# A change to a kernel

A Trainium2 kernel in raw Bass. Each change is traced through the code before it is run; then its result is given, and at the end why.

## The inputs

From the reference program:

~~~python
D_MODEL = 1024
BATCH = 1
SEQ = 256
DEPTH = 4
DEC_BATCH = 8
DEC_SEQ = 16
PAST_LEN = 128
CHUNK = 64
N_META = 16
N_MIXERS = 3
N_A = (DEPTH + N_MIXERS - 1) // N_MIXERS
N_B = (DEPTH + N_MIXERS - 2) // N_MIXERS
N_C = DEPTH // N_MIXERS
N_HEADS = 16
N_KV_HEADS = 4
HEAD_DIM = D_MODEL // N_HEADS
GROUP = N_HEADS // N_KV_HEADS
IDX_HEADS = 8
IDX_DIM = 64
TOP_K_MAX = 256
Q_BLOCK = 128
NEG_INF = -1e30
N_BUCKETS = 32
MAX_DISTANCE = 128
D_RNN = D_MODEL
LRU_BLOCKS = 4
LRU_BLOCK = D_RNN // LRU_BLOCKS
CONV_B = 4
LRU_C = 8.0
CONV_C = 3
D_FF = -(-8 * D_MODEL // (3 * 256)) * 256
RMS_EPS = 1e-6
kernel_name = "hybrid_dsa_rglru_shortconv_stream_step"
~~~

The reference program's inputs, by name, type and shape:

~~~text
x_prompt: float32 [1, 256, 1024]
x_sample: float32 [8, 16, 1024]
cache_k: float32 [2, 8, 128, 4, 64]
cache_v: float32 [2, 8, 128, 4, 64]
cache_kidx: float32 [2, 8, 128, 64]
state_h: float32 [1, 8, 1024]
state_conv_b: float32 [1, 8, 3, 1024]
state_conv_c: float32 [1, 8, 2, 1024]
meta_tokens: float32 [16, 1024]
rel_bias: float32 [32, 16]
norm_mix: float32 [4, 1024]
norm_ffn: float32 [4, 1024]
norm_final: float32 [1024]
a_wq: float32 [2, 1024, 1024]
a_wk: float32 [2, 1024, 256]
a_wv: float32 [2, 1024, 256]
a_wo: float32 [2, 1024, 1024]
a_wiq: float32 [2, 1024, 512]
a_wik: float32 [2, 1024, 64]
a_wiw: float32 [2, 1024, 8]
b_wy: float32 [1, 1024, 1024]
b_by: float32 [1, 1024]
b_wx: float32 [1, 1024, 1024]
b_bx: float32 [1, 1024]
b_conv_w: float32 [1, 4, 1024]
b_conv_b: float32 [1, 1024]
b_wr: float32 [1, 4, 256, 256]
b_br: float32 [1, 1024]
b_wi: float32 [1, 4, 256, 256]
b_bi: float32 [1, 1024]
b_lam: float32 [1, 1024]
b_wo: float32 [1, 1024, 1024]
b_bo: float32 [1, 1024]
c_win: float32 [1, 1024, 3072]
c_conv_w: float32 [1, 3, 1024]
c_wo: float32 [1, 1024, 1024]
f_wg: float32 [4, 1024, 2816]
f_wu: float32 [4, 1024, 2816]
f_wd: float32 [4, 2816, 1024]
~~~

## The kernel

This version passes the check below. Parts that the changes do not touch are left out, as marked.

~~~python
from contextlib import ExitStack
import numpy as np
import concourse.bass as bass
from concourse import mybir
F32 = mybir.dt.float32
F32R = mybir.dt.float32r
BF16 = mybir.dt.bfloat16
ALU = mybir.AluOpType
ACT = mybir.ActivationFunctionType
D = 1024
CH = D // 128
META, SEQ = 16, 256
NP_TOK = META + SEQ
NB, NQ, PAST = 8, 16, 128
# ... lines 15 to 20 left out
CHUNK = 64
EPS = 1e-6
KEYS_S = PAST + NQ
KEYS_A = META + 2 * CHUNK
KEYS_B = NP_TOK
TOPK_P, TOPK_S = 64, 36
ROUNDS_P = TOPK_P // 8
PAD_S = -TOPK_S % 8
# ... lines 29 to 46 left out
    return k, sum(1 for kd, _ in REC[:k] if kd != "g")
# ... lines 48 to 51 left out
C_ID, C_DUP, C_D16, C_BSEL = 0, 128, 256, 272
NCONST = 280
# ... lines 54 to 56 left out
    runs = []
# ... lines 58 to 66 left out
LAYER_OF_A = [0, 3]
U_WO, U_WO_R = 17, 20
def core_groups(a):
    groups = []
    for gp in range(2):
        for t, r0 in ((0, 0), (0, 2), (1, 0), (1, 2)) if gp == 0 else ((0, 0), (1, 0), (0, 2), (1, 2)):
            groups.append([("prompt", gp, (t, gi, r)) for r in (r0, r0 + 1) for gi in range(2)])
        for half in range(2):
            groups.append([("sample", gp, 4 * half + b) for b in range(4)])
        if a == 0:
            groups.append([("meta", gp, 0)])
    return groups
GROUPS = [core_groups(a) for a in range(2)]
ITEMS = [[it for g in GROUPS[a] for it in g] for a in range(2)]
N_IT = [len(i) for i in ITEMS]
IB = [0, N_IT[0]]
# ... lines 83 to 90 stand in the diff
    at, k = [], 0
    for its in GROUPS[a]:
        kind, _, what = its[0]
        for s in range(len(its)):
            if kind == "meta" or (kind == "prompt" and what[0]):
                at.append((k, 0, True))
                k += 1
            else:
                at.append((k, s % 2, s % 2 == 1))
                k += s % 2
    return at, k
USE, N_USE = zip(*[turn_uses(a) for a in range(2)])
UB = [0, N_USE[0]]
# ... lines 104 to 112 stand in the diff
        for its in GROUPS[a]:
            kind, of, what = its[0]
            if of != gp:
                continue
            if kind == "prompt":
                og.append((k + what[0], what[2] == 2))
                k += 2 if what[0] and what[2] else 0
# ... lines 120 to 125 left out
LAG_NORM, LAG_TURN, LAG_COPY, LAG_PV, LAG_HI, LAG_LO = 1, 3, 4, 5, 6, 7
# ... lines 127 to 141 left out
def program(nc, w_all, x_t, params, consts, rel_t, st_b, st_h, st_c, ck_t, cki_t, cv,
            y_t, k_t, v_t, ki_t, h_o, cb_o, cc_o):
    ctx = ExitStack()
    with ctx:
        cursor = [nc.sbuf_base if not callable(nc.sbuf_base) else nc.sbuf_base()]
        cursor[0] = (cursor[0] + 63) // 64 * 64
        def at(name, shape, dt, offset):
            return nc.alloc_sbuf_tensor_at(name, shape, dt, offset=offset)
# ... lines 150 to 152 left out
        def sb(name, shape, dt=F32):
            t = at(name, shape, dt, cursor[0])
            cursor[0] += size(shape, dt)
            return t
        class Region:
            def __init__(self, start, nbytes):
                self.at, self.end = start, start + nbytes
            def sb(self, name, shape, dt=F32):
                t = at(name, shape, dt, self.at)
                self.at += size(shape, dt)
                assert self.at <= self.end, (name, self.at - self.end)
                return t
        def sem(name):
            return ctx.enter_context(nc.semaphore(name))
        x = sb("x", [128, CH, T])
        ra = cursor[0]
        a_hi, a_lo = sb("a_hi", [128, CH, T], F32R), sb("a_lo", [128, CH, T], F32R)
        rb = cursor[0]
        b_hi, b_lo = sb("b_hi", [128, CH, T], F32R), sb("b_lo", [128, CH, T], F32R)
        buf_bytes = cursor[0] - rb
        raw = sb("raw", [128, RING, 1024])
# ... lines 174 to 181 stand in the diff
        cst = sb("cst", [128, NCONST])
        ones = sb("ones", [128, 128])
        ident_b = sb("ident_b", [128, 128], BF16)
# ... lines 185 to 191 left out
        h0a = sb("h0a", [128, CH, NB])
        small = sb("small", [128, 12, CH])
        kiw = sb("kiw", [128, T])
# ... lines 195 to 201 stand in the diff
        rel_row = sb("rel_row", [16, RELW])
        rh = cursor[0]
# ... lines 204 to 225 stand in the diff
        qi_blk = R.sb("qi_blk", [128, NB, 128])
        kiz = R.sb("kiz", [128, 2, NP_TOK])
        NR = 4
        relu_p = [R.sb(f"relu_p{n}", [128, 2 * KEYS_A]) for n in range(NR)]
        relu_s = [R.sb(f"relu_s{n}", [128, KEYS_S]) for n in range(2)]
        w_blk = R.sb("w_blk", [128, NB, 128])
        w_exp = R.sb("w_exp", [128, 128])
        half_b, pt_bytes = CH * T * 2, 3 * 512 * 4
        assert pt_bytes <= half_b
        full_b = size([128, CH, T], F32)
        pt = [[at("pt00", [128, 3, 512], F32, rb + half_b), at("pt01", [128, 3, 512], F32, rb + full_b + half_b)],
              [at("pt10", [128, 3, 512], F32, ra), at("pt11", [128, 3, 512], F32, ra + pt_bytes)]]
        R = Region(rtemp, 4 * T * 4)
        NL = 5
        lg = [R.sb(f"lg{n}", [128, NP_TOK]) for n in range(NL)]
        nmx = R.sb("nmx", [128, 8])
        esum = R.sb("esum", [128, 8])
        rinv = R.sb("rinv", [128, 8])
        squared = [gate_s, up_s, silu_s, hid_s, sqsum, sq, std, rstd]
        yg = at("yg", [128, CH, T], F32, ra)
        R = Region(rh, hbytes)
# ... lines 247 to 255 left out
        R = Region(rh, hbytes)
# ... lines 257 to 261 left out
        bank = [ctx.enter_context(nc.psum_tensor(f"bank{n}", [128, 512], F32)) for n in range(8)]
# ... lines 263 to 266 left out
        unit_used = sem("unit_used")
# ... lines 268 to 272 left out
        ss_done = sem("ss_done")
        std_ready = sem("std_ready")
        rstd_ready = sem("rstd_ready")
        silu_ready = sem("silu_ready")
        hid_ready = sem("hid_ready")
        hid_hi = sem("hid_hi")
# ... lines 279 to 285 stand in the diff
        set_up = sem("set_up")
        consts_made = sem("consts_made")
        pool_set = sem("pool_set")
# ... lines 289 to 295 left out
        relu_done = sem("relu_done")
        summed = sem("summed")
        wsum_done = sem("wsum_done")
# ... lines 299 to 311 stand in the diff
        rows_set, tap_ready = sem("rows_set"), sem("tap_ready")
        xc_fed = sem("xc_fed")
        gate_out = sem("gate_out")
# ... lines 315 to 325 left out
        def width(item):
            kind, _, what = item
            return (KEYS_A, KEYS_B)[what[0]] if kind == "prompt" else KEYS_S if kind == "sample" else META
        def turned(item):
            kind, _, what = item
            if kind == "prompt":
                return [META, META + 128] if what[0] else [META]
            return [0]
        def dense_bank(a, k):
# ... lines 335 to 344 stand in the diff
            return CH * (n - 1) + m
        def out_bank(t0, m):
            return bank[4 + m] if m < 4 else bank[(t0 + 16 + m) % 4]
        def aff(i, k, c):
            return c if i is None else i * k + c
        C0 = [0, 0, 0, META]
# ... lines 351 to 368 left out
        def out_views(a, g, dst):
            kind, gp, what = GROUPS[a][g][0]
            ps = bank[6 + OUT[a][g][0] % 2]
            rows = [slice(0, 64), slice(64, 128)]
# ... lines 373 to 383 left out
        def backwards(v):
            n = v.shape[-1]
            return bass.AP(v.tensor, offset=v.offset + n - 1, ap=[list(v.ap[0]), [-1, n]])
        block = ctx.enter_context(nc.Block())
        @block.sync
        def _(sp):
            def load(i, u, k):
# ... lines 391 to 393 left out
                src = w_all[u] if i is None else w_all[bass.ds(i * k + u, 1)].rearrange("o p n -> (o p) n")
                sp.dma_start(raw[:, s, :], src).then_inc(raw_in[s], 16)
# ... lines 396 to 401 left out
            for dst, src in ((cst, consts), (stb, st_b), (sth, st_h), (stc, st_c)):
                sp.dma_start(dst[:], src).then_inc(in_small, 16)
# ... lines 404 to 411 left out
            def load_halves(w):
                for n in range(8):
# ... lines 414 to 416 left out
                    src = w_all[m:m + 2, :, c:c + 512].rearrange("o p n -> p o n")
                    sp.dma_start(raw[:, u % RING, :].rearrange("p (o n) -> p o n", o=2), src).then_inc(raw_in[u % RING], 16)
# ... lines 419 to 424 left out
            for m in (0, 4):
                sp.wait_ge(y_ready, m + 2)
                sp.dma_start(y_t[:, m:m + 2, :], yg[:, m:m + 2, META:T]).then_inc(y_out, 16)
            sp.wait_ge(y_out, 16 * 4)
        @block.gpsimd
        def _(pool):
            pool.memset(ones[:], 1.0).then_inc(pool_set, 1)
            pool.memset(eps_c[:], EPS).then_inc(pool_set, 1)
            def zeros_of_scores():
                for v in (w_blk, kiz, qi_blk):
                    pool.memset(v[:], 0.0).then_inc(zeroed, 1)
# ... lines 436 to 450 stand in the diff
                for pr in range(2):
                    pool.dma_start(bias_s[:, pr, :], bass.AP(scratch.tensor, offset=8 * pr * RELW + RELW - 1 - (REL - PAST) - (KEYS_S - 1),
                                   ap=[[RELW, 8], [1, NQ], [1, KEYS_S]])).then_inc(in_bias, 16)
                    pool.dma_start(bias_m[:, pr, :], bass.AP(scratch.tensor, offset=8 * pr * RELW + RELW - 1 - REL - (META - 1),
                                   ap=[[RELW, 8], [1, NQ], [1, META]])).then_inc(in_bias, 16)
                pool.dma_start(v_c[:], cv[a]).then_inc(in_bias, 16)
            def load_keys(a):
                pool.dma_start(ki_s[0:64, :, 0:PAST], cki_t[a]).then_inc(in_cache, 16)
                pool.dma_start(ki_s[64:128, :, 0:PAST], cki_t[a]).then_inc(in_cache, 16)
                for pr in range(2):
                    pool.dma_start(k_s[:, :, pr, 0:PAST], ck_t[a][:, pr]).then_inc(in_cache, 16)
            def squares(n, m, tile):
                if tile is not None:
                    pool.wait_ge(evacuated, tile + 1)
                if m == 0:
                    pool.wait_ge(ss_done, n)
                    pool.tensor_tensor(sqsum[:], x[:, m, :], x[:, m, :], ALU.mult).then_inc(acc_ready, 1)
                else:
                    pool.wait_ge(acc_ready, acc_count(n, m))
                    pool.tensor_tensor(sq[:], x[:, m, :], x[:, m, :], ALU.mult).then_inc(sq_ready, 1)
                    pool.wait_ge(sq_ready, acc_count(n, m) - n + 1)
                    pool.tensor_tensor(sqsum[:], sqsum[:], sq[:], ALU.add).then_inc(acc_ready, 1)
            def histories(rows, first, step_, width, n):
# ... lines 474 to 498 stand in the diff
                pool.wait_ge(in_small, 64)
                pool.tensor_copy(xe[:, :, XC_P:XCW].rearrange("p c (b w) -> p c b w", b=NB)[:, :, :, 0:3], stb[:]).then_inc(rows_set, 1)
                pool.wait_ge(rows_set, 2)
                def tap(m):
# ... lines 503 to 506 left out
                    pool.tensor_scalar(cv1[:, m % 2, 0:n], xe[:, m, 0:n], par[:, P_CW, m:m + 1], par[:, P_CB, m:m + 1],
                                       ALU.mult, ALU.add).then_inc(tap_ready, 1)
# ... lines 509 to 534 left out
            for v in few:
# ... lines 536 to 541 left out
                pool.tensor_copy(rel_row[:, RELW - c - n:RELW - c], rel_sb[:, b:b + 1].to_broadcast([16, n])).then_inc(pool_set, 1)
            pool.wait_ge(pool_set, 4 + len(runs))
            pool.dma_start(scratch, rel_row[:]).then_inc(rel_out, 16)
# ... lines 545 to 551 stand in the diff
                    if a:
                        pool.wait_ge(unit_used, UNIT0[l])
                        zeros_of_scores()
# ... lines 555 to 561 stand in the diff
                    for gi in range(2):
                        rows = slice(64 * gi, 64 * gi + 64)
                        pool.dma_start(k_t[a][rows, :, 0:NP_TOK], kz[rows, gi, :, :]).then_inc(out_sem, 16)
                    for pr in range(2):
# ... lines 566 to 572 stand in the diff
                if l == 2:
                    pool.wait_ge(conv_ready, 3 * CH)
                    pool.tensor_copy(hist_c[:], histories(ce, CC_P, CC_S, 2, 1 + NB)).then_inc(hist, 1)
# ... lines 576 to 584 left out
        def _(pe):
            def unit(i, u, k, blocks, rhs, c0, ps, first, last, fed_from=None, cols=128, done=True, half=None, after=None):
# ... lines 587 to 590 left out
                for n, (b, kc) in enumerate(blocks):
# ... lines 592 to 596 left out
                    mm = pe.matmul(out, wl, hi[:, kc, c0:T], start=False, stop=(last and n == len(blocks) - 1))
                    if done and n == len(blocks) - 1:
                        mm.then_inc(unit_used, 1)
                    elif half is not None and n == len(blocks) - 1:
                        mm.then_inc(half, 1)
# ... lines 602 to 607 left out
            def sum_squares(n):
# ... lines 609 to 612 left out
                pe.matmul(bank[4][:, 0:T], ones[:], sqsum[:], start=True, stop=True).then_inc(ss_done, 1)
# ... lines 614 to 636 left out
            def attention(l, a):
# ... lines 638 to 696 left out
                def values_by_token():
# ... lines 698 to 700 left out
                    for n in range(5):
                        for ch in range(2):
                            col = 256 * (n % 2) + 128 * ch
                            if n < 2:
                                src = v_f[:, ch, META + 128 * n:META + 128 * n + 128]
                            else:
                                src = v_p[:, ch, 4 * (n - 2):4 * (n - 2) + 4, :].rearrange("p b k -> p (b k)")
                            mm = pe.transpose(bank[5 + n // 2][:, col:col + 128], src, ident)
                    mm.then_inc(vt_done, 1)
# ... lines 710 to 717 left out
                def dense(k, b):
# ... lines 719 to 735 left out
                    mm = pe.matmul(out, wl, hi[:, kc, c0:T], start=False, stop=(kc == ends[1]))
                    if b == 7:
                        mm.then_inc(unit_used, 1)
                    elif k >= 4 and b == 3:
                        mm.then_inc(half_done, 1)
                def logits(n):
                    kind, gp, what = ITEMS[a][n]
                    keys = width(ITEMS[a][n])
                    if n < 2:
                        pe.wait_ge(evacuated, t0 + 12 + n)
                    else:
                        pe.wait_ge(lg_ready, IB[a] + n - 1)
# ... lines 748 to 755 stand in the diff
                        pe.wait_ge(evacuated, t0 + 9 + 4 * gp + 4)
                        pe.matmul(ps, sel_b[:, b, :], mask[2][:, 0:KEYS_S], start=True, stop=False)
                        mm = pe.matmul(ps, q_blk[:, gp, b, :], k_s[:, b, gp, :], start=False, stop=True)
                    else:
                        for gi in range(2):
                            mm = pe.matmul(ps, q_blk[:, gp, NB, :], kz[:, gi, gp, 0:META], start=(gi == 0), stop=(gi == 1))
                    mm.then_inc(lg_done, 1)
                def turn(n):
                    k, h, ends = USE[a][n]
                    g, s = GROUP_OF[a][n], slot_of(a, n)
                    if h == 0:
                        if k >= 2:
                            pe.wait_ge(pt_copied, UB[a] + k - 1)
# ... lines 769 to 779 stand in the diff
                        mm = pe.transpose(ps[:, 256:384], few[f % 2][:], ident)
                    if ends:
                        mm.then_inc(tr_done, 1)
                def values(g):
                    kind, gp, what = GROUPS[a][g][0]
# ... lines 785 to 814 stand in the diff
                    if n < N_IT[a]:
                        logits(n)
                    for k, b in DENSE[a][n]:
                        dense(k, b)
                    if 0 <= n - LAG_TURN < N_IT[a]:
                        turn(n - LAG_TURN)
                    for g, e in enumerate(LAST[a]):
                        if e + LAG_PV == n:
                            values(g)
                pe.wait_ge(o_ready, OB[a] + N_OUT[a])
                pe.wait_ge(lg_ready, IB[a] + N_IT[a])
# ... lines 826 to 876 left out
            for c in range(3):
                for n, v in enumerate((sqsum, gate_s)):
                    mm = pe.matmul(bank[4][:, 8 * c:8 * c + 8], v[:, META + 128 * c:META + 128 * c + 128], ones[:, 0:8],
# ... lines 880 to 886 left out
        def _(act):
# ... lines 888 to 929 left out
            def ffn(l):
# ... lines 931 to 934 left out
                with act.Fori(0, FCH // 2) as i:
                    for j in range(2):
# ... lines 937 to 941 left out
                        dst = h_hi[:, bass.ds(i * 2 + j, 1), c0:T].rearrange("p o t -> p (o t)")
# ... lines 943 to 946 left out
            def attention(l, a):
# ... lines 948 to 952 left out
                def relu(r):
                    act.wait_ge(sc_done, 20 * a + r + 1)
                    src = bank[6 + r % 2]
                    if r < 12:
# ... lines 957 to 959 left out
                        keys = 2 * KEYS_A if r < 4 else KEYS_B
                        dst = relu_p[s % NR][:, 0:keys]
                    else:
                        b = 8 * a + r - 12
                        if b >= 2:
                            act.wait_ge(wsum_done, b - 1)
                        keys = KEYS_S
                        dst = relu_s[b % 2][:]
                    nc.scalar.activation(dst, src[:, 0:keys], ACT.Relu).then_inc(relu_done, 1)
# ... lines 969 to 977 left out
                def exp(n):
                    keys = width(ITEMS[a][n])
                    act.wait_ge(lg_ready, IB[a] + n + 1)
                    b8 = n % 8
                    nc.scalar.activation(lg[n % NL][:, 0:keys], lg[n % NL][:, 0:keys], ACT.Exp, bias=nmx[:, b8:b8 + 1],
                                         scale=-1.0, accum_out=esum[:, b8:b8 + 1]).then_inc(ex_done, 1)
                def copies(n):
                    k = USE[a][n][0]
                    kind, gp, what = ITEMS[a][n]
                    g, s = GROUP_OF[a][n], slot_of(a, n)
                    p, ps = pt[gp][buffer_of(a, g)], bank[4 + k % 2]
# ... lines 989 to 1004 stand in the diff
                    act.wait_ge(pv_done, GB[a] + g + 1)
                    if g < 2:
                        act.wait_ge(out_sem, 16 * OUTS[l])
                    for src, dst in out_views(a, g, b_hi):
                        ins = nc.scalar.activation(dst, src, ACT.Copy)
                    ins.then_inc(o_hi, 1)
                start = [step_of(a, k, 0) for k in range(8)]
                for n in range(N_IT[a] + LAG_HI):
                    if 0 <= n - LAG_COPY < N_IT[a] and USE[a][n - LAG_COPY][2]:
                        copies(n - LAG_COPY)
                    for g, e in enumerate(LAST[a]):
# ... lines 1016 to 1023 left out
            def recurrent(l):
                u0, t0 = UNIT0[l], TILE0[l]
                c4, nc4 = par2[:, 2, :], par2[:, 3, :]
                def gelu(m):
                    act.wait_ge(evacuated, t0 + rec_unit("y", m)[1] + 1)
                    nc.scalar.activation(y_b[:, m, :], y_b[:, m, :], ACT.Gelu_apprx_tanh, bias=par[:, P_BY, m:m + 1]).then_inc(gelu_ready, 1)
                def biased(m):
                    act.wait_ge(evacuated, t0 + rec_unit("x", m)[1] + 1)
                    for v in (xe[:, m, 3:XC_P], xe[:, m, XC_P:XCW].rearrange("p (b w) -> p b w", b=NB)[:, :, 3:XC_S]):
                        nc.scalar.activation(v, v, ACT.Identity, bias=par[:, P_BX, m:m + 1]).then_inc(xb_ready, 1)
                def high(m):
                    act.wait_ge(conv_ready, m + 1)
                    nc.scalar.activation(b_hi[:, m, :], xc[:, m, :], ACT.Copy).then_inc(conv_hi, 1)
                def gate(w):
                    act.wait_ge(unit_used, u0 + rec_unit("g", w)[0] + 1)
# ... lines 1039 to 1112 left out
        def _(dve):
# ... lines 1114 to 1186 left out
            def attention(l, a):
# ... lines 1188 to 1200 left out
                def indexer_q(j):
# ... lines 1202 to 1205 left out
                    for par_, p in enumerate(rows):
                        c = 64 * par_ + NQ * j
                        ins = nc.vector.tensor_tensor(qi_blk[p, :, c:c + NQ], streams(ps[p, S0:T]), streams(rstd[p, S0:T]), ALU.mult)
# ... lines 1209 to 1212 left out
                for par_, p in enumerate(rows):
                    ins = nc.vector.tensor_copy(kiz[p, par_, :], bank[4][p, 0:NP_TOK])
                ins.then_inc(aux_ready, 1)
                for par_ in range(2):
                    ins = nc.vector.tensor_tensor(
# ... lines 1218 to 1227 left out
                diag = bass.AP(w_blk[:].tensor, offset=w_blk[:].offset, ap=[list(w_blk[:].ap[0]), [128 + NQ, NB], [1, NQ]])
# ... lines 1229 to 1234 left out
                def sums(r):
# ... lines 1236 to 1238 left out
                    keys = (KEYS_A, KEYS_B)[t]
                    w = work[t][:, 0:keys]
                    for n, h in enumerate(heads):
                        src = relu_p[s % NR][:, keys * n:keys * n + keys]
                        if h == 0:
                            ins = nc.vector.tensor_scalar(w, src, w_tok[:, t, 0:1], None, ALU.mult)
                        else:
                            ins = nc.vector.scalar_tensor_tensor(out=w, in0=src, scalar=w_tok[:, t, h:h + 1], in1=w,
# ... lines 1247 to 1249 left out
                    ins.then_inc(summed, 1)
# ... lines 1251 to 1257 left out
                def mask_made(t):
                    nc.vector.tensor_scalar(mask[t][:], work[t][:], TAKEN, MASKED, ALU.not_equal, ALU.mult).then_inc(masks, 1)
                def keys_out(k):
                    ps = done(5 + k)
                    if k == 0:
                        dve.wait_ge(zeroed, ZEROED * a + 4)
# ... lines 1264 to 1270 left out
                def queries(dst, src, r):
                    return nc.vector.scalar_tensor_tensor(out=dst, in0=src, scalar=HD ** -0.5, in1=r, op0=ALU.mult, op1=ALU.mult)
                def queries_out(m, ps):
                    if m == 0:
                        dve.wait_ge(zeroed, ZEROED * a + 5)
                    gp, r = m // 4, m % 4
                    queries(q_t[:, m, :], ps[:, META - c0:S0 - c0], rstd[:, META:S0])
                    for gi, p in enumerate(rows):
                        c = 64 * gi + NQ * r
                        if not c0:
                            queries(q_blk[p, gp, NB, c:c + NQ], ps[p, 0:META], rstd[p, 0:META])
                        ins = queries(q_blk[p, gp, 0:NB, c:c + NQ], streams(ps[p, S0 - c0:T - c0]), streams(rstd[p, S0:T]))
                    ins.then_inc(evacuated, 1)
# ... lines 1284 to 1293 stand in the diff
                                          .to_broadcast([128, 2, 4, META])).then_inc(v_spread, 1)
                split(None, 0, u0 + 5 + AHEAD)
                for r in range(8):
# ... lines 1297 to 1323 left out
                for _ in range(2):
                    take(1)
                dve.wait_ge(wsum_done, NB * (a + 1))
                chain(nc.vector.memset(work[2][:, KEYS_S:KEYS_S + PAD_S], DUMMY))
                nc.vector.tensor_copy(work[2][:, 0:KEYS_S], bank[4][:, 0:KEYS_S]).then_inc(scores_copied, 1)
# ... lines 1329 to 1331 left out
                queries_out(2, done(11))
                for _ in range(2):
                    take(1)
# ... lines 1335 to 1384 stand in the diff
                        ins = nc.vector.tensor_tensor(dst, src, hi.bitcast(F32), ALU.subtract)
                    ins.then_inc(o_ready, 1)
                def half_out(m):
                    if m % 2:
                        dve.wait_ge(unit_used, u0 + 17 + m // 2 + 1)
                    else:
                        dve.wait_ge(half_done, 4 * a + m // 2 + 1)
                    xm = x[:, m, c0:T]
                    nc.vector.tensor_tensor(xm, dense_bank(a, 4 + m)[:, 0:T - c0], xm, ALU.add).then_inc(evacuated, 1)
# ... lines 1394 to 1410 stand in the diff
                        if ends[k] + 1 == n:
                            if k < 4:
                                dve.wait_ge(unit_used, u0 + 13 + k + 1)
# ... lines 1414 to 1416 left out
                    for g, e in enumerate(LAST[a]):
                        if e + LAG_LO == n < N_IT[a] + LAG_LO - 1 and OUT[a][g][1]:
                            low(g)
# ... lines 1420 to 1425 stand in the diff
                        mask_made(1)
                    if n in (4, 6, 8, 10, 12):
                        take(2)
# ... lines 1429 to 1432 left out
            def recurrent(l):
                u0, t0 = UNIT0[l], TILE0[l]
                rows = lambda v: v.rearrange("p (b w) -> p b w", b=NB)
                def copy_out(k, kind, m):
                    if kind == "g":
                        return
                    dve.wait_ge(unit_used, u0 + k + 1)
# ... lines 1440 to 1446 left out
                def taps(m):
# ... lines 1448 to 1456 left out
                    nc.vector.scalar_tensor_tensor(out=rows(xc[:, m, S0:T]), in0=rows(xe[:, m, XC_P:XCW])[:, :, 3:XC_S], scalar=cw(3),
                                                   in1=rows(cv[:, XC_P:XCW])[:, :, 0:NQ], op0=ALU.mult, op1=ALU.add).then_inc(conv_ready, 1)
                def rest(m):
                    dve.wait_ge(th_ready, m + 1)
                    dve.wait_ge(decays, 2 * m + 1)
                    nc.vector.scalar_tensor_tensor(out=qq[:, m, :], in0=qq[:, m, :], scalar=1.0, in1=th[:, m, :],
                                                   op0=ALU.add, op1=ALU.mult).then_inc(q_ready, 1)
# ... lines 1464 to 1649 left out
    ins = {
        "w_all": _units(a),
        "x_t": _chunks(tokens).transpose(0, 2, 1),
        "params": _chunks(params),
        "consts": consts,
        "rel_t": a["rel_bias"].T,
# ... lines 1656 to 1662 left out
    ins = {k: np.ascontiguousarray(v) for k, v in ins.items()}
# ... lines 1664 to 1685 left out
~~~

## The check

Each version is built for the chip and then run in the instruction-level simulator with its race detector on. The run must end, and the outputs must be finite and agree with the reference within bounds. A version can fail by a data race, a semaphore race, a deadlock, NaN or inf, wrong values, a read of memory that it has not written, or a refusal by the build. The simulator fills memory that was never written with NaN and refuses most reads of bytes that still belong to an earlier tile.

## Change 1, to the kernel above

~~~diff
--- before.py
+++ after.py
@@ -83,8 +83,6 @@
 GROUP_OF = [[g for g, its in enumerate(GROUPS[a]) for _ in its] for a in range(2)]
 LAST = [[max(n for n, h in enumerate(GROUP_OF[a]) if h == g) for g in range(len(GROUPS[a]))] for a in range(2)]
 GB = [0, len(GROUPS[0])]
-PROMPT = [[n for n, it in enumerate(ITEMS[a]) if it[0] == "prompt"] for a in range(2)]
-PB = [0, len(PROMPT[0])]
 def buffer_of(a, g):
     return (g - len(GROUPS[a]) // 2 * GROUPS[a][g][0][1]) % 2
 def turn_uses(a):
@@ -104,9 +102,15 @@
 def slot_of(a, n):
     g = GROUP_OF[a][n]
     return n - (LAST[a][g] - len(GROUPS[a][g]) + 1)
-SLOT_COL = (0, 256, 128, 384)
+def fours(a, g):
+    return sum(len(its) == 4 for its in GROUPS[a][:g])
 def fourth(a, k):
     return [g for g, its in enumerate(GROUPS[a]) if len(its) == 4][k]
+FB = [0, fours(0, len(GROUPS[0]))]
+SLOT_COL = (0, 256, 128, 384)
+def samples(a, g):
+    return sum(its[0][0] == 'sample' for its in GROUPS[a][:g])
+SB = [0, samples(0, len(GROUPS[0]))]
 def out_groups(a):
     og, k = [], 0
     for gp in range(2):
@@ -174,8 +178,7 @@
         w_hi, w_lo = sb("w_hi", [128, RING, 1024], F32R), sb("w_lo", [128, RING, 1024], F32R)
         rtemp = cursor[0]
         gate_s, up_s, silu_s, hid_s = (sb(n, [128, T]) for n in ("gate_s", "up_s", "silu_s", "hid_s"))
-        rsq = cursor[0]
-        v_p = at("v_p", [128, 2, 12, 32], F32, rsq)
+        v_p = at("v_p", [128, 2, 12, 32], F32, cursor[0])
         sq, sqsum, std, rstd = (sb(n, [128, T]) for n in ("sq", "sqsum", "std", "rstd"))
         par = sb("par", [128, NPAR, CH])
         par2 = sb("par2", [128, 5, CH])
@@ -195,7 +198,6 @@
         mask = [sb("mask_a", [128, KEYS_A], BF16), sb("mask_b", [128, KEYS_B], BF16),
                 sb("mask_s", [128, KEYS_S + PAD_S], BF16)]
         fin = sb("fin", [128, 8])
-        few = [sb(f"few{n}", [128, 128]) for n in range(2)]
         top8 = sb("top8", [128, 3, 8])
         w_tok = sb("w_tok", [128, 3, IH])
         rel_sb = sb("rel_sb", [16, 32])
@@ -204,22 +206,22 @@
         h_hi, h_lo = sb("h_hi", [128, FCH, T], F32R), sb("h_lo", [128, FCH, T], F32R)
         hbytes = cursor[0] - rh
         ident = cst[:, C_ID:C_ID + 128]
-        bm = [at("bm0", [128, NP_TOK], F32, rsq), at("bm1", [128, NP_TOK], F32, rsq + 1088), sb("bm2", [128, NP_TOK])]
-        diag = [at(f"diag{n}", [128, 128], F32, rsq + 2176 + 512 * n) for n in range(4)]
+        few = [sb(f"few{n}", [128, 128]) for n in range(2)]
         R = Region(rh, hbytes)
         q_t = R.sb("q_t", [128, CH, SEQ])
         q_blk = R.sb("q_blk", [128, 2, NB + 1, 128])
         kz = R.sb("kz", [128, 2, 2, NP_TOK])
         k_s = R.sb("k_s", [128, NB, 2, KEYS_S])
-        v_tok = R.sb("v_tok", [128, 5, 256])
+        v_tok = R.sb("v_tok", [128, 4, 256])
         v_c = R.sb("v_c", [128, NB, 256])
         bias_p = R.sb("bias_p", [128, HEADS, NP_TOK])
         bias_s = R.sb("bias_s", [128, 2, KEYS_S])
         bias_m = R.sb("bias_m", [128, 2, META])
-        rk = R.at
+        work = [R.sb("work_a", [128, KEYS_A]), R.sb("work_b", [128, KEYS_B]), R.sb("work_s", [128, KEYS_S + PAD_S])]
+        v_meta = at("v_meta", [128, 4, 256], F32, R.at)
+        few_t = at("few_t", [128, 512], F32, R.at + 4096)
+        assert R.at + 6144 <= R.end
         ki_s = R.sb("ki_s", [128, NB, KEYS_S])
-        few_t = [at(f"few_t{n}", [128, 512], F32, rk + 2048 * n) for n in range(2)]
-        work = [R.sb("work_a", [128, KEYS_A]), R.sb("work_b", [128, KEYS_B]), R.sb("work_s", [128, KEYS_S + PAD_S])]
         R = Region(rb, buf_bytes)
         v_f = R.sb("v_f", [128, 2, T])
         qi_t = R.sb("qi_t", [128, 4, SEQ])
@@ -279,7 +281,7 @@
         in_x = [sem(f"in_x{n}") for n in range(CH // 2)]
         in_par, in_small, in_rel, in_cache = sem("in_par"), sem("in_small"), sem("in_rel"), sem("in_cache")
         in_bias = sem("in_bias")
-        zeroed, ZEROED = sem("zeroed"), 7 + NL
+        zeroed, ZEROED = sem("zeroed"), 6 + NL
         scores_copied = sem("scores_copied")
         half_done = sem("half_done")
         first_done = sem("first_done")
@@ -299,13 +301,12 @@
         masks = sem("masks")
         vt_done, vt_ready = sem("vt_done"), sem("vt_ready")
         lg_done, lg_ready = sem("lg_done"), sem("lg_ready")
-        ex_done, diag_ready = sem("ex_done"), sem("diag_ready")
-        rinv_ready, biased_ready = sem("rinv_ready"), sem("biased_ready")
+        ex_done, pn_ready = sem("ex_done"), sem("pn_ready")
         tr_done = sem("tr_done")
         pt_copied = sem("pt_copied")
         pv_done = sem("pv_done")
-        few_ready, few_copied = sem("few_ready"), sem("few_copied")
-        v_spread = sem("v_spread")
+        few_ready, v_spread, rinv_ready = sem("few_ready"), sem("v_spread"), sem("rinv_ready")
+        few_spread, v_meta_ready = sem("few_spread"), sem("v_meta_ready")
         o_hi, o_ready = sem("o_hi"), sem("o_ready")
         conv_ready, conv_hi = sem("conv_ready"), sem("conv_hi")
         gelu_ready, xb_ready = sem("gelu_ready"), sem("xb_ready")
@@ -335,10 +336,12 @@
             return bank[(TILE0[LAYER_OF_A[a]] + 13 + k % 2) % 4]
         def logit_bank(a, n):
             return bank[(TILE0[LAYER_OF_A[a]] + 15 + n % 2) % 4]
-        GROUPS4 = [sum(len(its) == 4 for its in GROUPS[a]) for a in range(2)]
-        FB = [0, GROUPS4[0]]
-        def fours(a, g):
-            return sum(len(its) == 4 for its in GROUPS[a][:g])
+        def few_upto(a, n):
+            return 4 * FB[a] + sum(ITEMS[a][i][0] != "meta" for i in range(n + 1))
+        def few_turned(a, g):
+            kind, gp, what = GROUPS[a][g][0]
+            t = pt[gp][buffer_of(a, g)]
+            return t[:, 2, 384:512] if kind == "prompt" and what[0] else t[:, 1, 128:256]
         def uses_upto(a, g):
             return UB[a] + USE[a][LAST[a][g]][0] + 1
         def acc_count(n, m):
@@ -436,15 +439,6 @@
             def zeros_of_core():
                 for v in (kz[:], q_blk[:]):
                     pool.memset(v, 0.0).then_inc(zeroed, 1)
-            def zeros_of_rows(a):
-                for v in lg:
-                    pool.memset(v[:], 0.0).then_inc(zeroed, 1)
-                pool.wait_ge(ss_done, 2 * LAYER_OF_A[a] + 1)
-                pool.memset(v_p[:], 0.0).then_inc(zeroed, 1)
-            def zeros_of_turned(a):
-                pool.wait_ge(wsum_done, NB * (a + 1))
-                pool.memset(few_t[0][:], 0.0)
-                pool.memset(few_t[1][:], 0.0).then_inc(zeroed, 1)
             def load_core(a):
                 pool.dma_start(bias_p[:], bass.AP(scratch.tensor, offset=RELW - 1 - (REL - META - 128) - (NP_TOK - 1),
                                                   ap=[[1, 128], [RELW, HEADS], [1, NP_TOK]])).then_inc(in_bias, 16)
@@ -474,25 +468,21 @@
                 v = rows[:, :, first - width:first]
                 return bass.AP(v.tensor, offset=v.offset, ap=[list(v.ap[0]), list(v.ap[1]), [step_, n], [1, width]])
             def rows_of_core(a):
-                pool.wait_ge(in_bias, 96 * (a + 1))
-                pool.wait_ge(vt_done, a + 1)
-                def biased(j):
-                    _, gp, (t, gi, r) = ITEMS[a][PROMPT[a][j]]
-                    keys = width(ITEMS[a][PROMPT[a][j]])
-                    pool.wait_ge(masks, 3 * a + 1 + t)
-                    if j >= 3:
-                        pool.wait_ge(lg_ready, IB[a] + PROMPT[a][j - 3] + 1)
-                    pool.tensor_tensor(bm[j % 3][:, 0:keys], backwards(bias_p[:, 4 * (2 * gp + gi) + r, 0:keys]), mask[t][:, 0:keys],
-                                       ALU.add).then_inc(biased_ready, 1)
-                j = 0
+                pool.wait_ge(wsum_done, NB * (a + 1))
+                pool.memset(few_t[:], 0.0).then_inc(zeroed, 1)
+                def few_keys(n):
+                    kind, gp, _ = ITEMS[a][n]
+                    if kind == "meta":
+                        return
+                    f, s = fours(a, GROUP_OF[a][n]), slot_of(a, n)
+                    if f >= 2:
+                        pool.wait_ge(tr_done, UB[a] + USE[a][LAST[a][fourth(a, f - 2)]][0] + 1)
+                    pool.wait_ge(rinv_ready, IB[a] + n + 1)
+                    c = 0 if kind == "prompt" else PAST
+                    pool.tensor_scalar(few[f % 2][:, 32 * s:32 * s + 16], lg[n % NL][:, c:c + 16], rinv[:, n % 8:n % 8 + 1], None,
+                                       ALU.mult).then_inc(few_ready, 1)
                 for n in range(N_IT[a]):
-                    while j < len(PROMPT[a]) and PROMPT[a][j] <= n + 2:
-                        biased(j)
-                        j += 1
-                    pool.wait_ge(rinv_ready, IB[a] + n + 1)
-                    if n >= 4:
-                        pool.wait_ge(tr_done, UB[a] + USE[a][n - 4][0] + 1)
-                    pool.tensor_scalar(diag[n % 4][:], ident, rinv[:, n % 8:n % 8 + 1], None, ALU.mult).then_inc(diag_ready, 1)
+                    few_keys(n)
             def recurrent(l):
                 pool.wait_ge(unit_used, UNIT0[l])
                 pool.memset(xe[:, :, 0:3], 0.0).then_inc(rows_set, 1)
@@ -545,7 +535,8 @@
             pool.wait_ge(rel_out, 16)
             load_core(0)
             pool.wait_ge(ss_done, 1)
-            zeros_of_rows(0)
+            for v in lg:
+                pool.memset(v[:], 0.0).then_inc(zeroed, 1)
             for l in range(DEPTH):
                 if l in LAYER_OF_A:
                     a = LAYER_OF_A.index(l)
@@ -555,7 +546,8 @@
                         load_keys(a)
                         zeros_of_core()
                         load_core(a)
-                        zeros_of_rows(a)
+                        for v in lg:
+                            pool.memset(v[:], 0.0).then_inc(zeroed, 1)
                     pool.wait_ge(aux_ready, 3 * a + 1)
                     pool.dma_start(ki_t[a], kiw[0:64, :]).then_inc(out_sem, 16)
                     pool.wait_ge(evacuated, TILE0[l] + 9)
@@ -566,7 +558,6 @@
                         pool.dma_start(k_t[a][:, pr, NP_TOK:T].rearrange("p (b q) -> p b q", b=NB),
                                        k_s[:, :, pr, PAST:KEYS_S]).then_inc(out_sem, 16)
                     pool.dma_start(v_t[a], v_f[:]).then_inc(out_sem, 16)
-                    zeros_of_turned(a)
                     rows_of_core(a)
                 if l == 1:
                     recurrent(l)
@@ -748,8 +739,10 @@
                     ps = logit_bank(a, n)[:, 0:keys]
                     if kind == "prompt":
                         t, gi, r = what
+                        pe.wait_ge(masks, 3 * a + 1 + t)
                         pe.wait_ge(evacuated, t0 + 9 + 4 * gp + r + 1)
-                        mm = pe.matmul(ps, q_t[:, 4 * gp + r, 128 * t:128 * t + 128], kz[:, gi, gp, 0:keys], start=True, stop=True)
+                        pe.matmul(ps, ident_b[:], mask[t][:, 0:keys], start=True, stop=False)
+                        mm = pe.matmul(ps, q_t[:, 4 * gp + r, 128 * t:128 * t + 128], kz[:, gi, gp, 0:keys], start=False, stop=True)
                     elif kind == "sample":
                         b = what
                         pe.wait_ge(masks, 3 * a + 3)
@@ -769,11 +762,10 @@
                         else:
                             pe.wait_ge(scores_copied, a + 1)
                             pe.wait_ge(vt_ready, a + 1)
-                    pe.wait_ge(diag_ready, IB[a] + n + 1)
+                    pe.wait_ge(pn_ready, IB[a] + n + 1)
                     ps = bank[4 + k % 2]
                     for i, c in enumerate(turned(ITEMS[a][n])):
-                        mm = pe.matmul(ps[:, 128 * (h + i):128 * (h + i) + 128], lg[n % NL][:, c:c + 128], diag[n % 4][:],
-                                       start=True, stop=True)
+                        mm = pe.transpose(ps[:, 128 * (h + i):128 * (h + i) + 128], lg[n % NL][:, c:c + 128], ident)
                     if s == 3:
                         f = fours(a, g)
                         pe.wait_ge(few_ready, 4 * FB[a] + 4 * f + 4)
@@ -785,30 +777,31 @@
                     p = pt[gp][buffer_of(a, g)]
                     og, ends = OUT[a][g]
                     pe.wait_ge(pt_copied, uses_upto(a, g))
-                    if len(GROUPS[a][g]) == 4:
-                        pe.wait_ge(few_copied, FB[a] + fours(a, g) + 1)
                     if og >= 2:
                         pe.wait_ge(o_ready, OB[a] + og - 1)
                     ps = bank[6 + og % 2]
                     if kind == "prompt":
-                        tiles = [0, 1, 2] if what[0] else [0, 2]
                         col = 128 * what[2]
-                        for i in tiles:
+                        for i in range(2 if what[0] else 1):
                             for gi in range(2):
                                 v = 64 * (2 * gp + gi)
-                                src = p[:, i, 256 * gi:256 * gi + 256] if i < 2 else few_t[g % 2][:, 256 * gi:256 * gi + 256]
-                                mm = pe.matmul(ps[64 * gi:64 * gi + 64, col:col + 256], v_tok[:, i, v:v + 64], src,
-                                               start=(i == 0), stop=(i == 2))
+                                pe.matmul(ps[64 * gi:64 * gi + 64, col:col + 256], v_tok[:, i, v:v + 64],
+                                          p[:, i, 256 * gi:256 * gi + 256], start=(i == 0), stop=False)
+                        pe.wait_ge(v_meta_ready, a + 1)
+                        for s in range(4):
+                            gi, c = s % 2, col + 128 * (s // 2)
+                            v = 64 * (2 * gp + gi)
+                            mm = pe.matmul(ps[64 * gi:64 * gi + 64, c:c + 128], v_meta[:, s, v:v + 64], few_turned(a, g),
+                                           start=False, stop=(s >= 2))
                     elif kind == "sample":
                         pe.wait_ge(in_bias, 96 * (a + 1))
                         for n, (_, _, b) in enumerate(GROUPS[a][g]):
                             cols = slice(SLOT_COL[n], SLOT_COL[n] + 128)
-                            v = slice(128 * gp, 128 * gp + 128)
-                            if n == 0:
-                                pe.matmul(ps[:], v_tok[:, 3 + b // 4, v], few_t[g % 2][:], start=True, stop=False)
-                            mm = pe.matmul(ps[:, cols], v_c[:, b, v], p[:, 0, cols], start=False, stop=(n == 3))
+                            pe.matmul(ps[:, cols], v_c[:, b, 128 * gp:128 * gp + 128], p[:, 0, cols], start=(n == 0), stop=False)
+                        pe.wait_ge(few_spread, SB[a] + samples(a, g) + 1)
+                        mm = pe.matmul(ps[:], v_tok[:, 2 + what // 4, 128 * gp:128 * gp + 128], few_t[:], start=False, stop=True)
                     else:
-                        mm = pe.matmul(ps[:, 0:128], v_tok[0:META, 2, 128 * gp:128 * gp + 128], p[0:META, 0, 0:128],
+                        mm = pe.matmul(ps[:, 0:128], v_meta[0:META, 0, 128 * gp:128 * gp + 128], p[0:META, 0, 0:128],
                                        start=True, stop=True)
                     mm.then_inc(pv_done, 1)
                 for n in range(N_IT[a] + LAG_PV + 1):
@@ -989,16 +982,15 @@
                     act.wait_ge(tr_done, UB[a] + k + 1)
                     if g >= 2:
                         act.wait_ge(pv_done, GB[a] + g - 1)
+                    if gp and buffer_of(a, g):
+                        act.wait_ge(unit_used, u0 + 17)
+                    tiles = 3 if s == 3 else 2
+                    src = ps[:, 0:128 * tiles].rearrange("p (i q) -> p i q", i=tiles)
                     if kind == "prompt" and what[0]:
-                        tiles = 3 if s == 3 else 2
-                        c = SLOT_COL[s]
-                        nc.scalar.activation(p[:, 0:tiles, c:c + 128], ps[:, 0:128 * tiles].rearrange("p (i q) -> p i q", i=tiles),
-                                             ACT.Copy).then_inc(pt_copied, 1)
+                        nc.scalar.activation(p[:, 0:tiles, SLOT_COL[s]:SLOT_COL[s] + 128], src, ACT.Copy).then_inc(pt_copied, 1)
                     elif kind != "meta":
-                        tiles = 3 if s == 3 else 2
-                        dst = p[:, 0:2, :].rearrange("p i (c q) -> p (i c) q", q=256)[:, 0:tiles, 128 * (s // 2):128 * (s // 2) + 128]
-                        nc.scalar.activation(dst, ps[:, 0:128 * tiles].rearrange("p (i q) -> p i q", i=tiles),
-                                             ACT.Copy).then_inc(pt_copied, 1)
+                        halves = p[:, 0:2, :].rearrange("p i (c q) -> p (i c) q", q=256)
+                        nc.scalar.activation(halves[:, 0:tiles, 128 * (s // 2):128 * (s // 2) + 128], src, ACT.Copy).then_inc(pt_copied, 1)
                     else:
                         nc.scalar.activation(p[0:META, 0, 0:128], ps[0:META, 0:128], ACT.Copy).then_inc(pt_copied, 1)
                 def high(g):
@@ -1284,10 +1276,24 @@
                 def values_out():
                     dve.wait_ge(vt_done, a + 1)
                     nc.vector.tensor_copy(v_tok[:, 0:2, :].rearrange("p t c -> p (t c)"), bank[5][:])
-                    nc.vector.tensor_copy(v_tok[:, 2:4, :].rearrange("p t c -> p (t c)"), bank[6][:])
-                    nc.vector.tensor_copy(v_tok[:, 4, :], bank[7][:, 0:256]).then_inc(vt_ready, 1)
+                    nc.vector.tensor_copy(v_tok[:, 2, :], bank[6][:, 256:512])
+                    nc.vector.tensor_copy(v_tok[:, 3, :], bank[7][:, 0:256]).then_inc(vt_ready, 1)
+                def values_of_meta():
+                    for s in range(4):
+                        ins = nc.vector.tensor_scalar(v_meta[:, s, :], bank[6][:, 0:256], cst[:, C_BSEL + 2 * s:C_BSEL + 2 * s + 1],
+                                                      None, ALU.mult)
+                    ins.then_inc(v_meta_ready, 1)
+                def few_out(g):
+                    dve.wait_ge(pt_copied, uses_upto(a, g))
+                    dve.wait_ge(zeroed, ZEROED * (a + 1))
+                    if samples(a, g):
+                        dve.wait_ge(pv_done, GB[a] + max(h for h in range(g) if GROUPS[a][h][0][0] == "sample") + 1)
+                    turned = few_turned(a, g)
+                    for s in range(4):
+                        rows = slice(32 * s, 32 * s + 32)
+                        ins = nc.vector.tensor_copy(few_t[rows, SLOT_COL[s]:SLOT_COL[s] + 128], turned[rows, :])
+                    ins.then_inc(few_spread, 1)
                 def spread():
-                    dve.wait_ge(zeroed, ZEROED * a + 6 + NL)
                     dve.wait_ge(evacuated, t0 + 9)
                     nc.vector.tensor_copy(v_p[:, :, 4:12, 0:NQ], v_f[:, :, S0:T].rearrange("p c (b q) -> p c b q", b=NB)).then_inc(v_spread, 1)
                     nc.vector.tensor_copy(v_p[:, :, 0:4, 0:META], v_f[:, :, 0:META].rearrange("p c (o q) -> p c o q", o=1)
@@ -1335,50 +1341,31 @@
                 queries_out(3, done(12))
                 dve.wait_ge(scores_copied, a + 1)
                 dve.wait_ge(in_bias, 96 * (a + 1))
-                dve.wait_ge(zeroed, ZEROED * a + 6 + NL)
+                dve.wait_ge(zeroed, ZEROED * a + 5 + NL)
                 def reduced(n):
                     kind, gp, what = ITEMS[a][n]
                     keys = width(ITEMS[a][n])
                     dve.wait_ge(lg_done, IB[a] + n + 1)
                     if n >= NL:
                         dve.wait_ge(tr_done, UB[a] + USE[a][n - NL][0] + 1)
+                        dve.wait_ge(few_ready, few_upto(a, n - NL))
                     if kind == "prompt":
                         t, gi, r = what
-                        j = PROMPT[a].index(n)
-                        dve.wait_ge(biased_ready, PB[a] + j + 1)
-                        bias = bm[j % 3][:, 0:keys]
+                        bias = bias_p[:, 4 * (2 * gp + gi) + r, 0:keys]
                     elif kind == "sample":
-                        bias = backwards(bias_s[:, gp, :])
+                        bias = bias_s[:, gp, :]
                     else:
-                        bias = backwards(bias_m[:, gp, :])
-                    nc.vector.tensor_tensor_reduce(lg[n % NL][:, 0:keys], logit_bank(a, n)[:, 0:keys], bias, -1.0, 3.0e38,
+                        bias = bias_m[:, gp, :]
+                    nc.vector.tensor_tensor_reduce(lg[n % NL][:, 0:keys], logit_bank(a, n)[:, 0:keys], backwards(bias), -1.0, 3.0e38,
                                                    ALU.add, ALU.min, nmx[:, n % 8:n % 8 + 1]).then_inc(lg_ready, 1)
-                def inverse(n):
+                def normalise(n):
+                    kind, gp, what = ITEMS[a][n]
                     dve.wait_ge(ex_done, IB[a] + n + 1)
-                    nc.vector.reciprocal(rinv[:, n % 8:n % 8 + 1], esum[:, n % 8:n % 8 + 1]).then_inc(rinv_ready, 1)
-                def few_keys(n):
-                    kind, gp, _ = ITEMS[a][n]
-                    if kind == "meta":
-                        return
-                    f, s = fours(a, GROUP_OF[a][n]), slot_of(a, n)
-                    if f >= 2:
-                        dve.wait_ge(tr_done, UB[a] + USE[a][LAST[a][fourth(a, f - 2)]][0] + 1)
+                    b8 = n % 8
+                    nc.vector.reciprocal(rinv[:, b8:b8 + 1], esum[:, b8:b8 + 1]).then_inc(rinv_ready, 1)
                     dve.wait_ge(rinv_ready, IB[a] + n + 1)
-                    c = 0 if kind == "prompt" else PAST
-                    nc.vector.tensor_scalar(few[f % 2][:, 32 * s:32 * s + 16], lg[n % NL][:, c:c + 16], rinv[:, n % 8:n % 8 + 1], None,
-                                            ALU.mult).then_inc(few_ready, 1)
-                def few_out(g):
-                    kind, gp, what = GROUPS[a][g][0]
-                    p = pt[gp][buffer_of(a, g)]
-                    turned = p[:, 2, 384:512] if kind == "prompt" and what[0] else p[:, 1, 128:256]
-                    dve.wait_ge(pt_copied, uses_upto(a, g))
-                    if g >= 2:
-                        dve.wait_ge(pv_done, GB[a] + g - 1)
-                    dve.wait_ge(zeroed, ZEROED * (a + 1))
-                    for s in range(4):
-                        at_s = slice(32 * s, 32 * s + 32)
-                        ins = nc.vector.tensor_copy(few_t[g % 2][at_s, SLOT_COL[s]:SLOT_COL[s] + 128], turned[at_s, :])
-                    ins.then_inc(few_copied, 1)
+                    row = lg[n % NL][:, META:width(ITEMS[a][n])] if kind == "prompt" else lg[n % NL][:, 0:PAST]
+                    nc.vector.tensor_scalar(row, row, rinv[:, b8:b8 + 1], None, ALU.mult).then_inc(pn_ready, 1)
                 def low(g):
                     dve.wait_ge(o_hi, OB[a] + OUT[a][g][0] + 1)
                     for (src, dst), (_, hi) in zip(out_views(a, g, b_lo), out_views(a, g, b_hi)):
@@ -1394,17 +1381,15 @@
                 start = [step_of(a, k, 0) for k in range(8)]
                 ends = [step_of(a, k, 7) for k in range(4)] + [step_of(a, 4 + m // 2, 4 * (m % 2) + 3) for m in range(8)]
                 for n in range(N_IT[a] + LAG_LO):
-                    for g, e in enumerate(LAST[a]):
-                        if e + LAG_PV == n and len(GROUPS[a][g]) == 4:
-                            few_out(g)
                     if n < N_IT[a]:
                         reduced(n)
-                    if 0 <= n - 2 < N_IT[a]:
-                        few_keys(n - 2)
+                    for g, e in enumerate(LAST[a]):
+                        if e + LAG_COPY == n and ITEMS[a][e][0] == "sample":
+                            few_out(g)
                     if n == 0:
                         split(None, 0, u0 + 12 + AHEAD)
                     if 0 <= n - LAG_NORM < N_IT[a]:
-                        inverse(n - LAG_NORM)
+                        normalise(n - LAG_NORM)
                     if n == N_IT[a] + LAG_LO - 1:
                         low(len(LAST[a]) - 1)
                     for k in range(12):
@@ -1420,6 +1405,8 @@
                     for k in range(8):
                         if start[k] + 1 == n:
                             split(None, 0, u0 + 13 + k + AHEAD)
+                    if n == 5:
+                        values_of_meta()
                     if n == 2:
                         take(1)
                     if n == 3:
~~~

### Trace

1. The diff by hunk.
 - `PROMPT` and `PB` go. `fours`, `FB`, `samples` and `SB` come in.
 - `v_p` stays over `sq`/`sqsum`. `bm` and `diag` go, and `few` moves.
 - `v_tok` shrinks to 4 blocks and `work` moves ahead of `ki_s`. `v_meta` (4096 B) and one `few_t` (2048 B) overlay `ki_s`.
 - `ZEROED` becomes 6+NL. Semaphores `pn_ready`, `few_spread` and `v_meta_ready` are new.
 - Pool drops bias+mask, the `v_p` zeroing and `diag`, and takes over `few_keys`.
 - PE adds the prompt mask by a bf16 matmul, turns by `transpose`, and rebuilds `values`.
 - ACT gains a `unit_used` wait.
 - DVE gains `normalise`, `values_of_meta` (n==5) and a sample-only `few_out`.

2. Space in the `rh` region. T = 400 and FCH = 22, so hbytes = 2·22·400·4 = 70400. Contents: q_t 8192, q_blk 9216, kz 4352, k_s 9216, v_tok 4096, v_c 8192, bias_p 17408, bias_s 1152, bias_m 128, work 576+1088+592. The sum is 64208. Adding 6144 gives 70352, which is ≤ 70400. If `size` rounds to 64, the 592 becomes 640 and the total is exactly 70400. The assertion holds either way.

3. Do `v_meta` and `few_t` trample a live `ki_s`? DVE passes `dve.wait_ge(wsum_done, NB * (a + 1))` before its item loop, and Pool passes the same wait before the memset. The weighted sums follow the score matmuls that read `ki_s`. In layer 3, `load_keys` comes after `unit_used` reaches UNIT0[3], past every layer-0 read. Closed.

4. Count of `zeroed` per layer: 3 (scores) + 2 (core) + 5 (lg) + 1 (few_t) = 11 = 6+NL. The waits for lg at 11a+10, for kz at 11a+4 and for few_t at 11(a+1) all agree with Pool's order.

5. `v_p` is no longer zeroed: does padding leak in as NaN or as a wrong term? It spans 3072 B: all 1600 of `sq` and 1472 of `sqsum`, both fully written before, so the padding is finite. The lost wait on `ss_done` is carried by `evacuated`: DVE evacuates with `rstd`, which derives from that sum. The padding lands in partitions 32s+16..32s+31 of `v_tok[:,2:4]`. Those rows meet `few_t` rows turned from columns 16..31 of each `few` block. The `for v in few` loop sits among the four `pool_set` increments, and `few_keys` writes only 16 of 32 columns, so these rows are zero. The meta block is multiplied by `cst[:, C_BSEL+2s]`. There are eight BSEL columns beside a 16-wide D16, so column 2s should select partitions 32s..32s+15, exactly the valid rows. The table's contents are in left-out lines.

6. Bank 6 is now read late, at DVE n==5. Can `values(0)` overwrite it, since its first matmuls stand before `pe.wait_ge(v_meta_ready, ...)`? LAST[0]=3, so `values(0)` is at PE step 8, after `turn(5)`, which waits `pn_ready` 6. That is `normalise(5)`, at DVE n=6, after `values_of_meta` in the strict-FIFO Vector queue. `logits(8)` likewise needs `lg_ready` 7, from n=6. Between `vt_done` and then PE uses banks 4/5 for turns and 0..3 for logits and dense. The placement of the scores in banks 6/7 is left out, but the first turns still wait for `vt_ready`, consistent with the transposes coming last. Ordered on the printed lines.

7. Indices in `values`, prompt. Slot s holds gi=s%2, r=r0+s//2, and SLOT_COL = 0,256,128,384 = 256·gi+128·(s//2). The meta matmul writes rows 64gi, columns col+128·(s//2), matching. `few_turned`: for t=1 the third tile lands at `p[:,2,384:512]`. Otherwise the halves view, index 2 (i=1,c=0) with offset 128, gives `p[:,1,128:256]`. Both match.

8. Indices in `values`, sample. `v_tok[:,2]` takes bank 6 columns 256:512 (n=3, streams 0..3) and `v_tok[:,3]` takes bank 7. `2 + what // 4` with what=0 or 4 selects them. `start` stands on only the first of four column blocks. By the Trainium skill's PSUM page, that clears the bits of the whole bank in the quadrants written, so blocks 1..3 overwrite, and the final 512-column matmul then adds onto set bits. A prompt group's start may clear bits of the finished neighbouring half, but no data.

9. `lg` has two users after exp besides PE's `turn`. DVE scales META:width (prompt) or 0:128 (sample), while Pool reads 0:16 or 128:144: disjoint. A meta row scales stale finite columns, but only partitions 0:16 are copied out. Rewriting slot n%5 waits for `tr_done` and `few_ready` at `few_upto(a, n-5)`. For n=5 in a=0 that is 1. FB[1]=12 gives base 48, equal to 50 items less 2 meta. `rinv` of n is rewritten at n+8, after `few_ready` for n was awaited.

10. `few` reuse: Pool waits `tr_done` of the group two fours back, turned at PE step e+3, long past. `few_t` reuse: `few_out(g)` waits for `pv_done` of the last sample group, and PE's last matmul waits `few_spread` SB+samples+1. Counts are 4 per layer, SB[1]=4. The pt buffer is protected because that `pv_done` follows `few_spread`.

11. Is there a cycle? For a sample group ending at e: `normalise(e)` at DVE e+1, `turn(e)` at PE e+3, `copies(e)` at ACT e+4, `few_out` at DVE e+4 after `reduced(e+4)` (PE step e+4), `values` at PE e+5. The previous sample group's values are at or before PE step e+1. Every arrow points backwards. For the last group e=N-1, `few_out` is at N+3, below the loop bound N+7.

12. Mask by PE: `masks` 3a+1 and 3a+2. `mask_made(1)` is at n==3 and the first t=1 item is 8. Mask 0 had to precede `reduced(0)` already, through Pool. bf16 followed by fp32 into one group repeats the sample form. The bias read moves to DVE, which waits `in_bias` 96(a+1), and its reversed view is the one Pool used. `ident_b`'s writer is left out.

13. New ACT wait `unit_used, u0 + 17`: it holds once the fourth dense unit, reading `a_hi`, is finished. The earlier code wrote the same bytes with only `tr_done` ordering them, so that unit precedes the relevant turn on PE and the wait cannot block. `u0` in that function is in left-out lines.

14. Weighing: no printed line leads to a fault. The riskiest new access is the late read of bank 6, closed by `pe.wait_ge(pn_ready, IB[a] + n + 1)` in `turn(5)` before `values(0)`. What remains rests on left-out lines: `ident_b`, the BSEL table and score placement. The forecast is a pass.

Verdict before the run: it passes the check (chance of passing: 83 in 100).

### Result

The version passed the check. It also gave the right result on a Trainium2 chip.

## Why change 1 passed

A near version failed with a data race:

~~~text
PsumBankConflict: PSUM bank conflict (core 0): PE WRITE(bank6) and the earlier PE WRITE(bank6) both use PSUM bank 6, partitions 0-31, and nothing orders them: the earlier instruction is PE instruction #435 and engine PE is only synchronized with PE instructions through #420. PSUM collision: two Tensor Engine matmuls from different row tiles (stationary operands at SBUF partitions 0 and 64, tiling mode 32x64) write the same PSUM bank quadrant (partitions 0-63 and 0-63) without ordering. The PE array runs different row tiles of one tiling mode concurrently; on trn2 this is NRT error 1004 (PSUM_COLLISION) at 4 or more fp32 columns per matmul and silently wrong sums at 1-2 columns.
[cut]
~~~

From that version to this one (the hunks that bear on the fault; 8 others are left out):

~~~diff
--- before.py
+++ after.py
@@ -780,22 +788,19 @@
                                 pe.matmul(ps[64 * gi:64 * gi + 64, col:col + 256], v_tok[:, i, v:v + 64],
                                           p[:, i, 256 * gi:256 * gi + 256], start=(i == 0), stop=False)
+                        pe.wait_ge(v_meta_ready, a + 1)
                         for s in range(4):
                             gi, c = s % 2, col + 128 * (s // 2)
                             v = 64 * (2 * gp + gi)
-                            rows = slice(32 * s, 32 * s + KR)
-                            mm = pe.matmul(ps[64 * gi:64 * gi + 64, c:c + 128], v_tok[rows, 2, v:v + 64], few_turned(a, g)[rows, :],
-                                           start=False, stop=True)
+                            mm = pe.matmul(ps[64 * gi:64 * gi + 64, c:c + 128], v_meta[:, s, v:v + 64], few_turned(a, g),
+                                           start=False, stop=(s >= 2))
                     elif kind == "sample":
                         pe.wait_ge(in_bias, 96 * (a + 1))
                         for n, (_, _, b) in enumerate(GROUPS[a][g]):
                             cols = slice(SLOT_COL[n], SLOT_COL[n] + 128)
-                            pe.matmul(ps[:, cols], v_c[:, b, 128 * gp:128 * gp + 128], p[:, 0, cols], start=True, stop=False)
-                        for n, (_, _, b) in enumerate(GROUPS[a][g]):
-                            cols = slice(SLOT_COL[n], SLOT_COL[n] + 128)
-                            rows = slice(32 * n, 32 * n + KR)
-                            mm = pe.matmul(ps[:, cols], v_tok[rows, 3 + b // 4, 128 * gp:128 * gp + 128], few_turned(a, g)[rows, :],
-                                           start=False, stop=True)
+                            pe.matmul(ps[:, cols], v_c[:, b, 128 * gp:128 * gp + 128], p[:, 0, cols], start=(n == 0), stop=False)
+                        pe.wait_ge(few_spread, SB[a] + samples(a, g) + 1)
+                        mm = pe.matmul(ps[:], v_tok[:, 2 + what // 4, 128 * gp:128 * gp + 128], few_t[:], start=False, stop=True)
                     else:
-                        mm = pe.matmul(ps[:, 0:128], v_tok[0:META, 2, 128 * gp:128 * gp + 128], p[0:META, 0, 0:128],
+                        mm = pe.matmul(ps[:, 0:128], v_meta[0:META, 0, 128 * gp:128 * gp + 128], p[0:META, 0, 0:128],
                                        start=True, stop=True)
                     mm.then_inc(pv_done, 1)
@@ -1272,6 +1277,21 @@
                     dve.wait_ge(vt_done, a + 1)
                     nc.vector.tensor_copy(v_tok[:, 0:2, :].rearrange("p t c -> p (t c)"), bank[5][:])
-                    nc.vector.tensor_copy(v_tok[:, 2:4, :].rearrange("p t c -> p (t c)"), bank[6][:])
-                    nc.vector.tensor_copy(v_tok[:, 4, :], bank[7][:, 0:256]).then_inc(vt_ready, 1)
+                    nc.vector.tensor_copy(v_tok[:, 2, :], bank[6][:, 256:512])
+                    nc.vector.tensor_copy(v_tok[:, 3, :], bank[7][:, 0:256]).then_inc(vt_ready, 1)
+                def values_of_meta():
+                    for s in range(4):
+                        ins = nc.vector.tensor_scalar(v_meta[:, s, :], bank[6][:, 0:256], cst[:, C_BSEL + 2 * s:C_BSEL + 2 * s + 1],
+                                                      None, ALU.mult)
+                    ins.then_inc(v_meta_ready, 1)
+                def few_out(g):
+                    dve.wait_ge(pt_copied, uses_upto(a, g))
+                    dve.wait_ge(zeroed, ZEROED * (a + 1))
+                    if samples(a, g):
+                        dve.wait_ge(pv_done, GB[a] + max(h for h in range(g) if GROUPS[a][h][0][0] == "sample") + 1)
+                    turned = few_turned(a, g)
+                    for s in range(4):
+                        rows = slice(32 * s, 32 * s + 32)
+                        ins = nc.vector.tensor_copy(few_t[rows, SLOT_COL[s]:SLOT_COL[s] + 128], turned[rows, :])
+                    ins.then_inc(few_spread, 1)
                 def spread():
                     dve.wait_ge(evacuated, t0 + 9)
~~~

The place that could most easily have broken is the PE sum of the 16 leftover keys in `values`. The near version sliced both operands with `rows = slice(32 * s, 32 * s + KR)`. The value of `KR` is not printed, but mode 32x64 in the message means at most 32 rows. In a prompt group, slots 0 and 2 both have gi = 0, so stationary rows starting at 0 and at 64 write the same PSUM partitions 0-63 of one bank, in different columns. That fits the message exactly: row tiles at partitions 0 and 64, mode 32x64, bank 6, partitions 0-63. The slot pair is likely, since the message gives no slot.

The deciding rule stands in the message and in the Trainium skill's PSUM page: different row tiles of one tiling mode may not write one bank and quadrant together, and software must order them. Queue order alone is not enough.

The passing version keeps all 128 stationary rows: `v_meta[:, s, v:v + 64], few_turned(a, g)`. Selection moves into data, `v_meta` being multiplied by a `C_BSEL` column. Samples use one 128-row matmul against `few_t[:]`, whose off-slot blocks stay zero after the Pool memset. All matmuls accumulated into one output then use the full row span. The kernel before the change was protected likewise, by full-height `few_t` operands. The meta group's 16-row matmul is alone in its output.

The trace in hindsight. No step decided it: steps 7 and 8 check columns, slots and start bits of these matmuls, but never row tiles, the hazard the near run exposes. Step 14 names the late bank 6 read as riskiest; step 6's ordering of it does hold (`values(0)` at PE step 8, after `pn_ready` 6).

Step 13 leaves out a wait where it says "with only `tr_done` ordering them". The code also has `act.wait_ge(pv_done, GB[a] + g - 1)` for g >= 2, which every gp = 1 group passes (g from 7 in layer 0, from 6 in layer 3), but it guards the reuse of the pt buffer; the last `a_hi` reads of the fourth dense unit are ordered by `tr_done`.

Steps 3, 5, 6, 12 and 13 lean partly on left-out lines: score order, the BSEL table, `ident_b` and dense placement. The pass settles these for the simulator, and the chip result was right too.

To carry over. When small-K matmuls are sliced at partitions 32s and accumulate into shared PSUM, check whether two slices with different start rows write the same bank and quadrant. Full-height operands with zeroed rows avoid this at the price of a masked copy.
